# A change to a kernel

A Trainium2 kernel in Tile. Each change is traced through the code before it is run; then its result is given, and at the end why.

## The inputs

From the reference program:

~~~python
D_MODEL = 1024
BATCH = 1
SEQ = 1024
DEPTH = 1
N_HEADS = 16
N_KV_GROUPS = 2
HEADS_PER_GROUP = N_HEADS // N_KV_GROUPS
HEAD_DIM = 64
NSA_WIDTH = N_HEADS * HEAD_DIM
KV_WIDTH = N_KV_GROUPS * HEAD_DIM
CMP_BLOCK = 32
CMP_STRIDE = 16
CMP_HIDDEN = 256
SEL_BLOCK = 64
N_SELECT = 8
WINDOW = 512
Q_BLOCK = 128
CONV_WIDTH = D_MODEL
CONV_KERNEL = 31
REL_BUCKETS = 32
REL_MAX_DIST = 128
EPS = 1e-6
MASK_VALUE = -1e30
FORCE_SCORE = 1e6
IN_WIDTH = NSA_WIDTH + 6 * KV_WIDTH + 3 * N_HEADS + NSA_WIDTH + 3 * CONV_WIDTH + 2 * D_MODEL
kernel_name = "hybrid_conformer_conv_nsa_gated_block"
_first_inputs = setup_inputs
_narrow_inputs = setup_inputs
~~~

The reference program's inputs, by name, type and shape:

~~~text
x: float32 [1, 1024, 1024]
norm_in_g: float32 [1, 1024]
w_in: float32 [1, 1024, 7984]
pos_ck: float32 [1, 32, 64]
w_ck1: float32 [1, 2048, 256]
w_ck2: float32 [1, 256, 64]
pos_cv: float32 [1, 32, 64]
w_cv1: float32 [1, 2048, 256]
w_cv2: float32 [1, 256, 64]
rel_bias: float32 [32, 16]
conv_w: float32 [1, 31, 1024]
conv_b: float32 [1, 1024]
conv_ln_g: float32 [1, 1024]
conv_ln_b: float32 [1, 1024]
w_conv_proj: float32 [1, 1024, 1024]
w_nsa_proj: float32 [1, 1024, 1024]
w_out: float32 [1, 1024, 1024]
norm_f_g: float32 [1024]
~~~

## The kernel

This version passes the check below. Parts that the changes do not touch are left out, as marked.

~~~python
from contextlib import ExitStack
import concourse.bass as bass
import concourse.tile as tile
from concourse import mybir
from concourse.masks import make_identity
from concourse._compat import with_exitstack
F32 = mybir.dt.float32
F32R = mybir.dt.float32r
AF = mybir.ActivationFunctionType
ALU = mybir.AluOpType
AX = mybir.AxisListType
PSUM = bass.MemoryType.PSUM
DRAM = bass.MemoryType.DRAM
P = 128
S = 1024
D = 1024
KT = D // P
NB = S // P
HALF = 512
NH = 16
HG = 8
DK = 64
NC = 63
TAPS = 31
EPS = 1e-6
BIG = 1e30
FORCE = 1e6
GONE = -3e6
TINY = 2.0 ** -126
C_Q = 0
C_KC = 1024
C_VC = 1152
C_KS = 1280
C_VS = 1408
C_KW = 1536
C_VW = 1664
C_ZN = 1840
C_GA = 2864
C_GB = 3888
C_ZC = 4912
C_MG = 5936
K_EDGE = 0
K_ROW = 384
K_KEEP = 385
K_ADD = 449
K_COLS = 513
LOW = -1000000
@with_exitstack
def hybrid_block(ctx, tc, x, norm_in_g, w_in, pos_ck, w_ck1, w_ck2, pos_cv, w_cv1, w_cv2,
# ... lines 50 to 52 left out
    x, w_in, out = x[0], w_in[0], out[0]
    def f(ap):
        return ap.bitcast(F32)
    def sub_low(eng, low, full, high):
        eng.tensor_tensor(low, full, f(high), op=ALU.subtract)
    const = ctx.enter_context(tc.tile_pool(name="const", bufs=1))
    big = ctx.enter_context(tc.tile_pool(name="big", bufs=1))
    wp = ctx.enter_context(tc.tile_pool(name="wp", bufs=2))
    dram = ctx.enter_context(tc.tile_pool(name="dram", bufs=1, space=DRAM))
    ident = const.tile([P, P], F32, name="ident")
    make_identity(nc, ident)
    ones = const.tile([P, P], F32, name="ones")
    nc.vector.memset(ones, 1.0)
    cs = const.tile([P, K_COLS], F32, name="cs")
    gates = const.tile([P, NB, 48], F32, name="gates")
    vec = const.tile([P, KT, 40], F32, name="vec")
    V_G, V_CB, V_LG, V_LB, V_CW = 0, 1, 2, 3, 4
    kca = const.tile([P, 2, DK], F32R, name="kca")
    kcb = const.tile([P, 2, DK], F32R, name="kcb")
    vcm = const.tile([P, 2, 2, P], F32R, name="vcm")
    QD = dram.tile([2, D, S], F32, name="QD")
    KD = dram.tile([2, 2, P, S], F32, name="KD")
    VD = dram.tile([2, 2, S, 192], F32, name="VD")
    ZD = dram.tile([D, S], F32, name="ZD")
    YD = dram.tile([2, D, S], F32, name="YD")
    GD = dram.tile([2 * D, S], F32, name="GD")
    OD = dram.tile([2, D, S], F32, name="OD")
    MD = dram.tile([D, S], F32, name="MD")
    TD = dram.tile([NH, P, 384], F32, name="TD")
    KP = 4
    def load_w(src):
        raw = wp.tile([P, KP, P], F32, tag="raw", name="raw", bufs=3)
        nc.sync.dma_start(raw, src.rearrange("(k p) n -> p k n", p=P))
        return raw
    def split_w(src, kq):
        raw = load_w(src[kq * KP * P:(kq + 1) * KP * P, :])
        wh = wp.tile([P, KP, P], F32R, tag="wh", name="wh", bufs=3)
        wl = wp.tile([P, KP, P], F32R, tag="wl", name="wl", bufs=3)
        nc.scalar.activation(wh, raw, AF.Copy)
        sub_low(nc.gpsimd, wl, raw, wh)
        return wh, wl
    def mm_tile(src, acts, mk):
        pss = [mk(), mk()]
        for kq in range(KT // KP):
            wh, wl = split_w(src, kq)
            for hf in range(2):
                mh, ml = acts[0][hf], acts[1][hf]
                for k in range(KP):
                    kk = kq * KP + k
                    nc.tensor.matmul(pss[hf], wh[:, k, :], mh[:, kk, :], start=(kk == 0), stop=False)
                    nc.tensor.matmul(pss[hf], wh[:, k, :], ml[:, kk, :], start=False, stop=False)
                    nc.tensor.matmul(pss[hf], wl[:, k, :], mh[:, kk, :], start=False, stop=(kk == KT - 1))
        return pss
    def rsqrt_mean(pool, ss, n, w, tag):
        v = pool.tile([P, w], F32, tag=f"{tag}v", name=f"{tag}v")
        s = pool.tile([P, w], F32, tag=f"{tag}s", name=f"{tag}s")
        y = pool.tile([P, w], F32, tag=f"{tag}y", name=f"{tag}y")
        parts = ss if isinstance(ss, list) else [ss]
        pw = w // len(parts)
        for j, part in enumerate(parts):
# ... lines 113 to 120 left out
    def big_pair():
        return [[big.tile([P, KT, HALF], F32R, tag=f"b{part}{hf}", name="act") for hf in range(2)]
                for part in range(2)]
    hT = big_pair()
    with ExitStack() as c1:
        pp = c1.enter_context(tc.tile_pool(name="pp", bufs=8, space=PSUM))
        def bank():
            return pp.tile([P, HALF], F32, tag="mm", name="mm")
        with ExitStack() as c0:
            p0 = c0.enter_context(tc.tile_pool(name="p0", bufs=1))
            xts = []
            for t in range(NB):
                xt = p0.tile([P, D], F32, tag="xt", name="xt", bufs=8)
                (nc.sync if t % 2 == 0 else nc.scalar).dma_start(xt, x[t * P:(t + 1) * P])
                xts.append(xt)
            rows = p0.tile([P, D], F32, name="rows")
# ... lines 137 to 147 left out
            bk = p0.tile([32, 384], F32, name="bk")
            rb = p0.tile([32, NH], F32, name="rb")
# ... lines 150 to 153 left out
            tv = p0.tile([NH, 384], F32, name="tv")
# ... lines 155 to 157 left out
            for hf in range(2):
                ss = p0.tile([P, 4], F32, tag="ss", name="ss", bufs=2)
                for j in range(4):
                    sq = p0.tile([P, D], F32, tag="sq", name="sq", bufs=2)
# ... lines 162 to 173 left out
        pc = c1.enter_context(tc.tile_pool(name="pc", bufs=1, reuse_waits="tile"))
        st = c1.enter_context(tc.tile_pool(name="st", bufs=2, reuse_waits="tile"))
        cv = pc.tile([P, KT, S], F32, name="cv")
        csum = pc.tile([P, S], F32, name="csum")
# ... lines 178 to 197 left out
        def pump(n):
            while n > 0 and taps:
                try:
                    next(taps[0])
                    n -= 1
                except StopIteration:
                    taps.pop(0)
        def project(col, evac, n=6):
            for hf, ps in enumerate(mm_tile(w_in[:, col:col + P], hT, bank)):
                evac(hf, ps)
            pump(n)
        def glu_pair(c0):
            us = []
            for ct in (c0, c0 + 1):
                u = pc.tile([P, TAPS - 1 + S], F32, tag="u", name="u", bufs=3)
                nc.gpsimd.memset(u[:, 0:TAPS - 1], 0.0)
                sg = st.tile([P, S], F32, tag="sg", name="sg", bufs=2)
                def ev_b(hf, ps):
                    nc.scalar.activation(sg[:, hf * HALF:(hf + 1) * HALF], ps, AF.Sigmoid)
                def ev_a(hf, ps):
                    o = TAPS - 1 + hf * HALF
                    nc.vector.tensor_tensor(u[:, o:o + HALF], ps, sg[:, hf * HALF:(hf + 1) * HALF], op=ALU.mult)
# ... lines 220 to 224 left out
        with ExitStack() as c2:
            cp = c2.enter_context(tc.tile_pool(name="cp", bufs=1, reuse_waits="tile"))
            w2s = []
            hidT = []
            for br, (col, pos, w1, w2) in enumerate(((C_KC, pos_ck, w_ck1, w_ck2), (C_VC, pos_cv, w_cv1, w_cv2))):
                w2t = cp.tile([P, 2, DK], F32, tag="w2t", name="w2t", bufs=2)
                nc.sync.dma_start(w2t, w2[0].rearrange("(l p) n -> p l n", p=P))
                prow = cp.tile([P, P], F32, tag="prow", name="prow", bufs=2)
# ... lines 233 to 236 left out
                posT = cp.tile([P, 16], F32, tag="posT", name="posT", bufs=2)
                nc.vector.tensor_copy(posT, pt[:, 0:16])
                xg = [cp.tile([P, 512], F32, tag=f"xg{g}", name="xg") for g in range(2)]
                def ev_x(hf, ps, xg=xg):
                    for g in range(2):
                        for s in range(2):
                            src = ps[g * DK:(g + 1) * DK, :].rearrange("p (m s) -> p m s", s=2)[:, :, s]
                            nc.scalar.activation(xg[g][s * DK:(s + 1) * DK, hf * 256:(hf + 1) * 256], src, AF.Copy)
                project(col, ev_x)
                xp = cp.tile([P, 16, P], F32, tag="xp", name="xp")
# ... lines 247 to 255 left out
                for q in range(4):
                    w1t = cp.tile([P, 4, 256], F32, tag="w1t", name="w1t", bufs=2)
# ... lines 258 to 261 left out
                sgh = cp.tile([P, 256], F32, tag="sgh", name="sgh", bufs=2)
# ... lines 263 to 267 left out
                if br == 0:
                    w2d = cp.tile([P, 2, P], F32, name="w2d")
                    for e in range(2):
                        nc.vector.tensor_copy(w2d[:, :, e * DK:(e + 1) * DK], w2t)
                    ht = cp.tile([P, 2, P], F32, name="ht")
# ... lines 273 to 284 left out
                else:
                    nc.vector.memset(f(vcm), 0.0)
                    for g in range(2):
                        hv = cp.tile([P, 2, P], F32, tag="hv", name="hv", bufs=2)
                        nc.gpsimd.memset(hv, 0.0)
                        for e in range(2):
                            nc.vector.tensor_copy(
                                hv[:, :, e * DK:e * DK + NC],
                                tp[:, 0:256].rearrange("p (j c) -> p j c", j=2)[:, :, g * NC:(g + 1) * NC])
                        vp = bank()
                        for j in range(2):
                            nc.tensor.matmul(vp[:, 0:DK], hv[:, j, :], w2t[:, j, :], start=(j == 0), stop=(j == 1))
                        for e in range(2):
                            r = slice(e * DK, (e + 1) * DK)
                            h0 = e * DK
                            l0 = DK - h0
                            nc.scalar.activation(vcm[r, g, e, h0:h0 + DK], vp[r, 0:DK], AF.Copy)
                            sub_low(nc.vector, vcm[r, g, e, l0:l0 + DK], vp[r, 0:DK], vcm[r, g, e, h0:h0 + DK])
        def ev_k(br):
            def ev(hf, ps):
                kh = st.tile([P, HALF], F32R, tag="eh", name="eh", bufs=2)
                kl = st.tile([P, HALF], F32R, tag="el", name="el", bufs=2)
                nc.scalar.activation(kh, ps, AF.Copy)
                sub_low(nc.vector, kl, ps, kh)
                sl = slice(hf * HALF, (hf + 1) * HALF)
                nc.sync.dma_start(KD[br, 0, :, sl], f(kh))
                nc.sync.dma_start(KD[br, 1, :, sl], f(kl))
            return ev
# ... lines 313 to 315 left out
        with ExitStack() as c2:
            cp = c2.enter_context(tc.tile_pool(name="cpv", bufs=1, reuse_waits="tile"))
            NV = 304
            raw = cp.tile([P, KT, NV], F32, name="rawv")
            wvh = cp.tile([P, KT, NV], F32R, name="wvh")
            wvl = cp.tile([P, KT, NV], F32R, name="wvl")
# ... lines 322 to 325 left out
            for t in range(NB):
                ps = bank()
                tk = slice(t * P, (t + 1) * P)
                tq = slice(t % 4 * P, (t % 4 + 1) * P)
                for k in range(KT):
                    hh, hl = (hT[part][t // 4][:, k, tq] for part in range(2))
                    nc.tensor.matmul(ps[:, 0:NV], hh, wvh[:, k, :], start=(k == 0), stop=False)
                    nc.tensor.matmul(ps[:, 0:NV], hh, wvl[:, k, :], start=False, stop=False)
                    nc.tensor.matmul(ps[:, 0:NV], hl, wvh[:, k, :], start=False, stop=(k == KT - 1))
                nc.scalar.activation(gates[:, t, :], ps[:, 256:NV], AF.Sigmoid)
                vt = st.tile([P, 4, 192], F32R, tag="vt", name="vt", bufs=2)
                pv = ps[:, 0:256].rearrange("p (a d) -> p a d", a=4)
                nc.scalar.activation(vt[:, :, 0:DK], pv, AF.Copy)
                nc.scalar.activation(vt[:, :, 2 * DK:3 * DK], pv, AF.Copy)
                sub_low(nc.vector, vt[:, :, DK:2 * DK], pv, vt[:, :, 0:DK])
                for br in range(2):
                    for g in range(2):
                        nc.sync.dma_start(VD[g, br, tk, :], f(vt[:, 2 * br + g, :]))
                pump(2)
        glu_pair(4)
        for t in range(KT):
            if t == 4:
                glu_pair(6)
            def ev_q(hf, ps):
                qh = st.tile([P, HALF], F32R, tag="eh", name="eh", bufs=2)
                ql = st.tile([P, HALF], F32R, tag="el", name="el", bufs=2)
                nc.scalar.activation(qh, ps, AF.Copy, scale=-DK ** -0.5)
                nc.vector.scalar_tensor_tensor(ql, ps, -DK ** -0.5, f(qh), op0=ALU.mult, op1=ALU.subtract)
                sl = slice(hf * HALF, (hf + 1) * HALF)
                nc.sync.dma_start(QD[0, t * P:(t + 1) * P, sl], f(qh))
                nc.sync.dma_start(QD[1, t * P:(t + 1) * P, sl], f(ql))
            project(C_Q + t * P, ev_q)
        for t in range(KT):
            def ev_zn(hf, ps):
                zs = st.tile([P, HALF], F32, tag="zs", name="zs", bufs=2)
                nc.scalar.activation(zs, ps, AF.Sigmoid)
                nc.vector.tensor_tensor(zs, ps, zs, op=ALU.mult)
                nc.sync.dma_start(ZD[t * P:(t + 1) * P, hf * HALF:(hf + 1) * HALF], zs)
            project(C_ZN + t * P, ev_zn, 8)
        pump(10 ** 6)
        lnp = c1.enter_context(tc.tile_pool(name="lnp", bufs=1, reuse_waits="tile"))
        mu = lnp.tile([P, S], F32, name="mu")
        for hf in range(2):
# ... lines 369 to 372 left out
        vsum = lnp.tile([P, S], F32, name="vsum")
        for k in range(KT):
            nc.vector.tensor_tensor(cv[:, k, :], cv[:, k, :], mu, op=ALU.subtract)
            sq = lnp.tile([P, S], F32, tag="sq", name="sq", bufs=2) if k else vsum
# ... lines 377 to 380 left out
        for hf in range(2):
            nc.tensor.matmul(pvs[hf], ones, vsum[:, hf * HALF:(hf + 1) * HALF], start=True, stop=True)
        rs = rsqrt_mean(lnp, pvs, D, S, "l")
        for k in range(KT):
            sg = st.tile([P, S], F32, tag="sg", name="sg", bufs=2)
# ... lines 386 to 391 left out
        for t in range(KT):
            def ev_zc(hf, ps):
                sl = slice(hf * HALF, (hf + 1) * HALF)
                zs = st.tile([P, HALF], F32, tag="zs", name="zs", bufs=2)
                nc.scalar.activation(zs, ps, AF.Sigmoid)
                nc.vector.tensor_tensor(zs, ps, zs, op=ALU.mult)
                nc.vector.tensor_tensor(zs, zs, cv[:, t, sl], op=ALU.mult)
                yh = st.tile([P, HALF], F32R, tag="eh", name="eh", bufs=2)
                yl = st.tile([P, HALF], F32R, tag="el", name="el", bufs=2)
                nc.scalar.activation(yh, zs, AF.Copy)
                sub_low(nc.vector, yl, zs, yh)
                nc.sync.dma_start(YD[0, t * P:(t + 1) * P, sl], f(yh))
                nc.sync.dma_start(YD[1, t * P:(t + 1) * P, sl], f(yl))
            project(C_ZC + t * P, ev_zc)
    pf = ctx.enter_context(tc.tile_pool(name="pf", bufs=2, space=PSUM))
    def fbank():
        return pf.tile([P, HALF], F32, tag="f", name="fb")
    with ExitStack() as c3:
        psS = c3.enter_context(tc.tile_pool(name="psS", bufs=3, space=PSUM))
        psT = c3.enter_context(tc.tile_pool(name="psT", bufs=2, space=PSUM))
        psO = c3.enter_context(tc.tile_pool(name="psO", bufs=1, space=PSUM))
        gp = c3.enter_context(tc.tile_pool(name="gp", bufs=1, reuse_waits="tile"))
        ap = c3.enter_context(tc.tile_pool(name="ap", bufs=2, reuse_waits="tile"))
        sp = c3.enter_context(tc.tile_pool(name="sp", bufs=2, reuse_waits="tile"))
        def merge_gates():
            for j in range(2 * KT):
                for hf, ps in enumerate(mm_tile(w_in[:, C_MG + j * P:C_MG + (j + 1) * P], hT, fbank)):
                    sl = slice(hf * HALF, (hf + 1) * HALF)
                    mg = ap.tile([P, HALF], F32, tag="mg", name="mg", bufs=1)
                    nc.scalar.activation(mg, ps, AF.Copy)
                    nc.sync.dma_start(GD[j * P:(j + 1) * P, sl], mg)
                yield
        filler = merge_gates()
        def fill(n):
            with tc.high_priority(offset=LOW):
                for _ in range(n):
                    next(filler, None)
        for g in range(2):
            K = {}
            V = {}
            for br in range(2):
                ka = gp.tile([P, S], F32R, tag=f"ka{br}", name="ka")
                kb = gp.tile([P, S], F32R, tag=f"kb{br}", name="kb")
                for part in range(2):
                    src = KD[br, part, g * DK:(g + 1) * DK, :]
                    nc.sync.dma_start(f(ka[part * DK:(part + 1) * DK, :]), src)
                    nc.sync.dma_start(f(kb[(1 - part) * DK:(2 - part) * DK, :]), src)
                vt = gp.tile([P, NB, 192], F32R, tag=f"v{br}", name="v")
                nc.sync.dma_start(f(vt), VD[g, br].rearrange("(c p) n -> p c n", p=P))
                K[br] = (ka, kb)
                V[br] = vt
            bt = gp.tile([P, HG, 256], F32, tag="bt", name="bt")
            for h8 in range(HG):
                row = TD[g * HG + h8].rearrange("p n -> (p n)")
                nc.sync.dma_start(bt[:, h8, :], row[127:127 + P * 383].rearrange("(p n) -> p n", n=383)[:, 0:256])
            bc = gp.tile([P, HG, 72], F32, tag="bc", name="bc")
            nc.gpsimd.memset(bc[:, :, 0:56], 0.0)
            nc.gpsimd.tensor_copy(bc[:, :, 56:72], bt.rearrange("p h (e s) -> p h e s", s=16)[:, :, :, 15])
            def select(qp):
                q = sp.tile([P, HG, 256], F32R, tag="q", name="q", bufs=2)
                for part in range(2):
                    nc.sync.dma_start(
                        f(q[part * DK:(part + 1) * DK]),
                        QD[part, g * 512:(g + 1) * 512, qp * 256:(qp + 1) * 256].rearrange("(h d) n -> d h n", h=HG))
                pcs, masks = [], []
                for b in range(2):
                    i = 2 * qp + b
                    cn = 8 * i + 7
                    sc = psS.tile([P, HALF], F32, tag="s", name="sb").rearrange("p (h c) -> p h c", h=HG)
                    for h8 in range(HG):
                        lhs = q[:, h8, b * P:(b + 1) * P]
                        nc.tensor.matmul(sc[:, h8, :], lhs, kca[:, g, :], start=True, stop=False)
                        nc.tensor.matmul(sc[:, h8, :], lhs, kcb[:, g, :], start=False, stop=True)
                    lt = sp.tile([P, HG, DK], F32, tag="lt", name="lt", bufs=2)
                    pcm = sp.tile([P, HG, DK], F32, tag="pcm", name="pcm", bufs=2)
                    nc.gpsimd.memset(pcm, 0.0)
                    L = lt[:, :, 0:cn]
                    nc.vector.tensor_tensor(L, sc[:, :, 0:cn], bc[:, :, 65 - 8 * i:72], op=ALU.add)
                    mn = sp.tile([P, HG], F32, tag="mn", name="mn")
                    nc.vector.tensor_reduce(mn, L, axis=AX.X, op=ALU.min)
                    nc.vector.tensor_tensor(L, L, mn.unsqueeze(2).broadcast_to([P, HG, cn]), op=ALU.subtract)
                    nc.scalar.activation(L, L, AF.Exp, scale=-1.0)
                    sm = sp.tile([P, HG], F32, tag="sm", name="sm")
                    nc.vector.tensor_reduce(sm, L, axis=AX.X, op=ALU.add)
                    nc.vector.tensor_scalar(sm, sm, 1e-30, None, op0=ALU.max)
                    rc = sp.tile([P, HG], F32, tag="rc", name="rc")
# ... lines 478 to 480 left out
                    if i < 4:
                        rg = sp.tile([P, HG], F32, tag="rg", name="rg")
                        if i == 0:
                            nc.vector.scalar_tensor_tensor(rg, rc, cs[:, K_ROW:K_ROW + 1], gc,
                                                           op0=ALU.mult, op1=ALU.mult)
                        else:
                            nc.vector.tensor_tensor(rg, rc, gc, op=ALU.mult)
                        nc.vector.tensor_tensor(pcm[:, :, 0:cn], L, rg.unsqueeze(2).broadcast_to([P, HG, cn]), op=ALU.mult)
                    else:
                        nc.vector.tensor_tensor(L, L, rc.unsqueeze(2).broadcast_to([P, HG, cn]), op=ALU.mult)
                        nc.vector.scalar_tensor_tensor(L, L, TINY, L, op0=ALU.is_ge, op1=ALU.mult)
                        nc.gpsimd.tensor_tensor(pcm[:, :, 0:cn], L, gc.unsqueeze(2).broadcast_to([P, HG, cn]), op=ALU.mult)
                        ih = sp.tile([P, 68], F32, tag="ih", name="ih")
                        nc.gpsimd.memset(ih, 0.0)
                        nc.vector.tensor_reduce(ih[:, 1:1 + cn], L.rearrange("p h c -> p c h"), axis=AX.X, op=ALU.add)
                        im = sp.tile([P, 16], F32, tag="im", name="im")
                        nc.vector.tensor_reduce(im, ih[:, 1:65].rearrange("p (j w) -> p j w", w=4), axis=AX.X, op=ALU.add)
# ... lines 498 to 501 left out
                        m8 = sp.tile([P, 8], F32, tag="m8", name="m8")
                        nc.vector.max(m8, im)
                        rp = sp.tile([P, 16], F32, tag="rp", name="rp")
                        nc.vector.match_replace(rp, m8, im, GONE)
                        msk = sp.tile([P, 16], F32, tag="msk", name="msk", bufs=4)
                        nc.vector.tensor_scalar(msk, rp, 0.5 * (GONE - FORCE), BIG, op0=ALU.is_gt, op1=ALU.mult)
                    pcs.append(pcm)
                    masks.append(msk)
                pch, pcl = [], []
                for hp2 in range(2):
                    tp = psT.tile([P, HALF], F32, tag="t", name="tb")
                    for hq in range(2):
                        hp = 2 * hp2 + hq
                        for b in range(2):
                            nc.tensor.transpose(tp[:, (2 * hq + b) * P:(2 * hq + b + 1) * P],
                                                pcs[b][:, 2 * hp:2 * hp + 2, :].rearrange("p h c -> p (h c)"), ident)
                    th = sp.tile([P, HALF], F32R, tag="pch", name="pch", bufs=3)
                    tl = sp.tile([P, HALF], F32R, tag="pcl", name="pcl", bufs=3)
# ... lines 520 to 524 left out
            def scores(q, h8, b, qp, br, msk):
# ... lines 526 to 532 left out
                elif n == 640:
                    cuts = [384, 256]
                else:
                    cuts = [HALF, n - HALF]
                pt = ap.tile([P, S if br == 0 else 640], F32, tag=f"p{br}", name="p", bufs=3)
                ac = ap.tile([P, 4], F32, tag="ac", name="ac", bufs=8)
                lhs = q[:, h8, b * P:(b + 1) * P]
                pieces = []
                o = 0
                for w in cuts:
                    s = psS.tile([P, HALF], F32, tag="s", name="sb")
                    ks = slice(first * P + o, first * P + o + w)
                    nc.tensor.matmul(s[:, 0:w], lhs, ka[:, ks], start=True, stop=False)
                    nc.tensor.matmul(s[:, 0:w], lhs, kb[:, ks], start=False, stop=True)
                    fw = min(max(far - o, 0), w)
                    if fw:
# ... lines 549 to 555 left out
                    if fw < w:
                        if br == 0 and i >= 4:
                            cm = ap.tile([P, P], F32, tag="cm", name="cm", bufs=3)
# ... lines 559 to 576 left out
            def softmax(parts, h8, qp, br):
                sm = ap.tile([P, 2], F32, tag="smx", name="smx", bufs=4)
                rc = ap.tile([P, 2], F32, tag="rcx", name="rcx", bufs=4)
                for b, (pt, n, mn) in enumerate(parts):
                    nc.scalar.activation(pt[:, 0:n], pt[:, 0:n], AF.Exp, bias=mn, scale=-1.0, accum_out=sm[:, b:b + 1])
                nc.vector.tensor_scalar(sm, sm, 1e-30, None, op0=ALU.max)
                nc.vector.reciprocal(rc, sm)
                gcol = (1 + br) * NH + g * HG + h8
                for b, (pt, n, mn) in enumerate(parts):
                    nc.gpsimd.tensor_scalar(pt[:, 0:n], pt[:, 0:n], rc[:, b:b + 1],
                                            gates[:, 2 * qp + b, gcol:gcol + 1], op0=ALU.mult, op1=ALU.mult)
            def weigh(O, parts, e, qp, br, last):
                lo = [0 if br == 0 else max(0, 2 * qp + b - 4) for b in range(2)]
                units = []
                for c in range(lo[0], 2 * qp + 2):
                    bs = [b for b in range(2) if lo[b] <= c <= 2 * qp + b]
                    units.append((c, bs))
                units.sort(key=lambda u: len(u[1]))
                banks, cur, used = [], [], 0
                for u in units:
                    if used + len(u[1]) > 4:
                        banks.append(cur)
                        cur, used = [], 0
                    cur.append((u, used))
                    used += len(u[1])
                banks.append(cur)
                for bi, bk in enumerate(banks):
                    tp = psT.tile([P, HALF], F32, tag="t", name="tb")
                    w = 0
                    for (c, bs), o in bk:
                        for j, b in enumerate(bs):
                            k0 = (c - lo[b]) * P
                            nc.tensor.transpose(tp[:, (o + j) * P:(o + j + 1) * P], parts[b][0][:, k0:k0 + P], ident)
                        w = (o + len(bs)) * P
                    th = ap.tile([P, HALF], F32R, tag="th", name="th", bufs=2)
                    tl = ap.tile([P, HALF], F32R, tag="tl", name="tl", bufs=2)
                    nc.scalar.activation(th[:, 0:w], tp[:, 0:w], AF.Copy)
                    sub_low(nc.vector, tl[:, 0:w], tp[:, 0:w], th[:, 0:w])
                    for ui, ((c, bs), o) in enumerate(bk):
                        lhs = V[br][:, c, e * DK:e * DK + P]
                        dst = O[:, e * 256 + bs[0] * P:e * 256 + (bs[-1] + 1) * P]
                        sl = slice(o * P, (o + len(bs)) * P)
                        end = last and bi == len(banks) - 1 and ui == len(bk) - 1
                        nc.tensor.matmul(dst, lhs, th[:, sl], start=False, stop=False)
                        nc.tensor.matmul(dst, lhs, tl[:, sl], start=False, stop=end)
            def attend(qp, sel):
                q, masks, pch, pcl = sel
                for hp in range(HG // 2):
                    fr = slice(g * 512 + hp * P, g * 512 + (hp + 1) * P)
                    tk = slice(qp * 256, (qp + 1) * 256)
                    zt = ap.tile([P, 256], F32, tag="zt", name="zt", bufs=2)
                    nc.sync.dma_start(zt, ZD[fr, tk])
                    O = psO.tile([P, HALF], F32, tag="o", name="ob")
                    for e in range(2):
                        h8 = 2 * hp + e
                        parts = {}
                        for br in (1, 0):
                            parts[br] = [scores(q, h8, b, qp, br, masks[b]) for b in range(2)]
                            softmax(parts[br], h8, qp, br)
                        sl = slice((hp % 2) * 256, (hp % 2 + 1) * 256)
                        dst = O[:, e * 256:(e + 1) * 256]
                        nc.tensor.matmul(dst, vcm[:, g, e, :], pch[hp // 2][:, sl], start=True, stop=False)
                        nc.tensor.matmul(dst, vcm[:, g, e, :], pcl[hp // 2][:, sl], start=False, stop=False)
                        weigh(O, parts[1], e, qp, 1, False)
                        weigh(O, parts[0], e, qp, 0, True)
                    ot = ap.tile([P, 256], F32, tag="ot", name="ot", bufs=2)
                    lo, hi = slice(0, DK), slice(DK, P)
                    nc.scalar.activation(ot[lo], O[hi, 0:256], AF.Copy)
                    nc.scalar.activation(ot[hi], O[lo, 256:512], AF.Copy)
                    nc.vector.tensor_tensor(ot[lo], O[lo, 0:256], ot[lo], op=ALU.add)
                    nc.vector.tensor_tensor(ot[hi], O[hi, 256:512], ot[hi], op=ALU.add)
                    nc.gpsimd.tensor_tensor(ot, ot, zt, op=ALU.mult)
                    oh = ap.tile([P, 256], F32R, tag="oh", name="oh", bufs=2)
                    ol = ap.tile([P, 256], F32R, tag="ol", name="ol", bufs=2)
                    nc.scalar.activation(oh, ot, AF.Copy)
                    sub_low(nc.gpsimd, ol, ot, oh)
                    nc.sync.dma_start(OD[0, fr, tk], f(oh))
                    nc.sync.dma_start(OD[1, fr, tk], f(ol))
                    if hp % 2:
                        fill(1)
            order = [0, 1, 2, 3]
            sels = {order[0]: select(order[0])}
            for n, qp in enumerate(order):
                if n + 1 < len(order):
                    sels[order[n + 1]] = select(order[n + 1])
                attend(qp, sels.pop(qp))
        fill(10 ** 3)
    ctx.enter_context(tc.high_priority(offset=2 * LOW))
    def load_big(src):
        acts = big_pair()
        for part in range(2):
            for hf in range(2):
                for q in range(2):
                    nc.sync.dma_start(
                        f(acts[part][hf][:, 4 * q:4 * q + 4, :]),
                        src[part, q * HALF:(q + 1) * HALF, hf * HALF:(hf + 1) * HALF].rearrange("(k p) n -> p k n", p=P))
        return acts
    ep = ctx.enter_context(tc.tile_pool(name="ep", bufs=2, reuse_waits="tile"))
    pe = ctx.enter_context(tc.tile_pool(name="pe", bufs=6, space=PSUM, reuse_waits="tile"))
    def ebank():
        return pe.tile([P, HALF], F32, tag="e", name="eb")
    ya = load_big(YD)
    for t in range(KT):
        for hf, ps in enumerate(mm_tile(w_conv_proj[0][:, t * P:(t + 1) * P], ya, ebank)):
            sl = slice(hf * HALF, (hf + 1) * HALF)
            gt = ep.tile([P, HALF], F32, tag="gt", name="gt", bufs=2)
            nc.sync.dma_start(gt, GD[t * P:(t + 1) * P, sl])
            nc.scalar.activation(gt, gt, AF.Sigmoid)
            mt = ep.tile([P, HALF], F32, tag="mt", name="mt", bufs=2)
            nc.vector.tensor_tensor(mt, ps, gt, op=ALU.mult)
            nc.sync.dma_start(MD[t * P:(t + 1) * P, sl], mt)
    oa = load_big(OD)
    mgh = ep.tile([P, KT, S], F32R, name="mgh", bufs=1)
    mgl = ep.tile([P, KT, S], F32R, name="mgl", bufs=1)
    for t in range(KT):
        for hf, ps in enumerate(mm_tile(w_nsa_proj[0][:, t * P:(t + 1) * P], oa, ebank)):
            sl = slice(hf * HALF, (hf + 1) * HALF)
            gt = ep.tile([P, HALF], F32, tag="gt", name="gt", bufs=2)
            nc.sync.dma_start(gt, GD[D + t * P:D + (t + 1) * P, sl])
            nc.scalar.activation(gt, gt, AF.Sigmoid)
            mt = ep.tile([P, HALF], F32, tag="mt", name="mt", bufs=2)
            nc.sync.dma_start(mt, MD[t * P:(t + 1) * P, sl])
            nc.vector.tensor_tensor(gt, ps, gt, op=ALU.mult)
            nc.vector.tensor_tensor(gt, gt, mt, op=ALU.add)
            nc.scalar.activation(mgh[:, t, sl], gt, AF.Copy)
            sub_low(nc.vector, mgl[:, t, sl], gt, mgh[:, t, sl])
    gf = ep.tile([P, D], F32, name="gf", bufs=1)
    nc.sync.dma_start(gf, norm_f_g.unsqueeze(0).broadcast_to([P, D]))
    x0 = big.tile([P, NB, HALF], F32, tag="b01", name="x0")
    ss = ep.tile([P, NB, 2], F32, name="ss", bufs=1)
    for dh in range(2):
        tg = ep if dh == 0 else big
        woh = tg.tile([P, KT, HALF], F32R, tag="woh" if dh == 0 else "b00", name="woh", bufs=1)
        wol = tg.tile([P, KT, HALF], F32R, tag="wol" if dh == 0 else "b10", name="wol", bufs=1)
# ... lines 711 to 718 left out
        for t in range(NB):
            tk = slice(t * P, (t + 1) * P)
            ds_ = slice(dh * HALF, (dh + 1) * HALF)
            xt = ep.tile([P, HALF], F32, tag="gt", name="xr", bufs=2)
            nc.sync.dma_start(xt, x[tk, ds_])
            ps = ebank()
            for k in range(KT):
                nc.tensor.matmul(ps, mgh[:, k, tk], woh[:, k, :], start=(k == 0), stop=False)
                nc.tensor.matmul(ps, mgh[:, k, tk], wol[:, k, :], start=False, stop=False)
                nc.tensor.matmul(ps, mgl[:, k, tk], woh[:, k, :], start=False, stop=(k == KT - 1))
            sq = ep.tile([P, HALF], F32, tag="mt", name="sq", bufs=2)
            dst = x0[:, t, :] if dh == 0 else xt
            nc.vector.tensor_tensor(dst, ps, xt, op=ALU.add)
            nc.scalar.activation(sq, dst, AF.Square, accum_out=ss[:, t, dh:dh + 1])
            if dh:
                s1 = ep.tile([P, 1], F32, tag="s1", name="s1")
                nc.vector.tensor_tensor(s1, ss[:, t, 0:1], ss[:, t, 1:2], op=ALU.add)
                r = rsqrt_mean(ep, s1, D, 1, "f")
                ot = ep.tile([P, D], F32, tag="ot", name="ot", bufs=2)
# ... lines 738 to 763 left out
_INS = ["x", "norm_in_g", "w_in", "pos_ck", "w_ck1", "w_ck2", "pos_cv", "w_cv1", "w_cv2", "rel_bias", "conv_w",
        "conv_b", "conv_ln_g", "conv_ln_b", "w_conv_proj", "w_nsa_proj", "w_out", "norm_f_g"]
def kernel(**inputs):
# ... lines 767 to 775 left out
    for name, a in given.items():
        arrays[f"in_{name}_dram"] = a
        args.append(nc.dram_tensor(f"in_{name}_dram", a.shape, _mybir.dt.from_np(a.dtype), kind="ExternalInput").ap())
    args.append(nc.dram_tensor("out_0_dram", (1, S, D), F32, kind="ExternalOutput").ap())
# ... lines 780 to 784 left out
~~~

## The check

Each version is built for the chip and then run in the instruction-level simulator with its race detector on. The run must end, and the outputs must be finite and agree with the reference within bounds. A version can fail by a data race, a semaphore race, a deadlock, NaN or inf, wrong values, a read of memory that it has not written, or a refusal by the build. The simulator fills memory that was never written with NaN and refuses most reads of bytes that still belong to an earlier tile. Tile gives a tile its slot at its first write; tiles of one tag take their slots in the order in which the code first writes them, while other ready work may be reordered; a deadlock over slots is found when the kernel is built. The race detector takes semaphore waits and drains, with what follows from them, as order. Queue order serves between TensorE's matmuls and transposes, except in the row-tile case below; on another engine it does not order a compute instruction's write after an earlier compute instruction's read, whatever the distance. It also counts as data races, when nothing orders them, two engines on one PSUM bank and 32-partition quadrant, reads included; two matmuls from different row tiles of one tiling mode into one bank and quadrant; and two Pool instructions in which different Q7 cores both read or both write the same 16 partitions, the cores being counted from each operand's start partition. A wait on an engine's compute instruction covers its earlier compute instructions. Most reads of SBUF or PSUM bytes last written under another tensor's name are refused, padding included.

## Change 1, to the kernel above

~~~diff
--- before.py
+++ after.py
@@ -91,6 +91,17 @@
         nc.scalar.activation(wh, raw, AF.Copy)
         sub_low(nc.gpsimd, wl, raw, wh)
         return wh, wl
+    def mm_seq(src, acts, mk):
+        ws = [split_w(src, kq) for kq in range(KT // KP)]
+        for hf in range(2):
+            ps = mk()
+            mh, ml = acts[0][hf], acts[1][hf]
+            for kk in range(KT):
+                (wh, wl), k = ws[kk // KP], kk % KP
+                nc.tensor.matmul(ps, wh[:, k, :], mh[:, kk, :], start=(kk == 0), stop=False)
+                nc.tensor.matmul(ps, wh[:, k, :], ml[:, kk, :], start=False, stop=False)
+                nc.tensor.matmul(ps, wl[:, k, :], mh[:, kk, :], start=False, stop=(kk == KT - 1))
+            yield hf, ps
     def mm_tile(src, acts, mk):
         pss = [mk(), mk()]
         for kq in range(KT // KP):
@@ -403,21 +414,22 @@
                 nc.sync.dma_start(YD[0, t * P:(t + 1) * P, sl], f(yh))
                 nc.sync.dma_start(YD[1, t * P:(t + 1) * P, sl], f(yl))
             project(C_ZC + t * P, ev_zc)
-    pf = ctx.enter_context(tc.tile_pool(name="pf", bufs=2, space=PSUM))
+    pf = ctx.enter_context(tc.tile_pool(name="pf", bufs=1, space=PSUM))
+    ev = ctx.enter_context(tc.tile_pool(name="ev", bufs=2, reuse_waits="tile"))
     def fbank():
         return pf.tile([P, HALF], F32, tag="f", name="fb")
     with ExitStack() as c3:
         psS = c3.enter_context(tc.tile_pool(name="psS", bufs=3, space=PSUM))
-        psT = c3.enter_context(tc.tile_pool(name="psT", bufs=2, space=PSUM))
+        psT = c3.enter_context(tc.tile_pool(name="psT", bufs=3, space=PSUM))
         psO = c3.enter_context(tc.tile_pool(name="psO", bufs=1, space=PSUM))
         gp = c3.enter_context(tc.tile_pool(name="gp", bufs=1, reuse_waits="tile"))
         ap = c3.enter_context(tc.tile_pool(name="ap", bufs=2, reuse_waits="tile"))
         sp = c3.enter_context(tc.tile_pool(name="sp", bufs=2, reuse_waits="tile"))
         def merge_gates():
             for j in range(2 * KT):
-                for hf, ps in enumerate(mm_tile(w_in[:, C_MG + j * P:C_MG + (j + 1) * P], hT, fbank)):
+                for hf, ps in mm_seq(w_in[:, C_MG + j * P:C_MG + (j + 1) * P], hT, fbank):
                     sl = slice(hf * HALF, (hf + 1) * HALF)
-                    mg = ap.tile([P, HALF], F32, tag="mg", name="mg", bufs=1)
+                    mg = ev.tile([P, HALF], F32, tag="ev", name="mg")
                     nc.scalar.activation(mg, ps, AF.Copy)
                     nc.sync.dma_start(GD[j * P:(j + 1) * P, sl], mg)
                 yield
@@ -426,6 +438,7 @@
             with tc.high_priority(offset=LOW):
                 for _ in range(n):
                     next(filler, None)
+        fill(2 * KT)
         for g in range(2):
             K = {}
             V = {}
@@ -448,23 +461,26 @@
             nc.gpsimd.memset(bc[:, :, 0:56], 0.0)
             nc.gpsimd.tensor_copy(bc[:, :, 56:72], bt.rearrange("p h (e s) -> p h e s", s=16)[:, :, :, 15])
             def select(qp):
-                q = sp.tile([P, HG, 256], F32R, tag="q", name="q", bufs=2)
-                for part in range(2):
-                    nc.sync.dma_start(
-                        f(q[part * DK:(part + 1) * DK]),
-                        QD[part, g * 512:(g + 1) * 512, qp * 256:(qp + 1) * 256].rearrange("(h d) n -> d h n", h=HG))
+                q = []
+                for hp in range(HG // 2):
+                    qt = sp.tile([P, 2, 256], F32R, tag="q", name="q", bufs=6)
+                    for part in range(2):
+                        r0 = g * 512 + hp * P
+                        nc.sync.dma_start(
+                            f(qt[part * DK:(part + 1) * DK]),
+                            QD[part, r0:r0 + P, qp * 256:(qp + 1) * 256].rearrange("(h d) n -> d h n", h=2))
+                    q += [qt[:, 0, :], qt[:, 1, :]]
                 pcs, masks = [], []
                 for b in range(2):
                     i = 2 * qp + b
                     cn = 8 * i + 7
                     sc = psS.tile([P, HALF], F32, tag="s", name="sb").rearrange("p (h c) -> p h c", h=HG)
                     for h8 in range(HG):
-                        lhs = q[:, h8, b * P:(b + 1) * P]
+                        lhs = q[h8][:, b * P:(b + 1) * P]
                         nc.tensor.matmul(sc[:, h8, :], lhs, kca[:, g, :], start=True, stop=False)
                         nc.tensor.matmul(sc[:, h8, :], lhs, kcb[:, g, :], start=False, stop=True)
-                    lt = sp.tile([P, HG, DK], F32, tag="lt", name="lt", bufs=2)
-                    pcm = sp.tile([P, HG, DK], F32, tag="pcm", name="pcm", bufs=2)
-                    nc.gpsimd.memset(pcm, 0.0)
+                    lt = sp.tile([P, HG, DK], F32, tag="lt", name="lt", bufs=3)
+                    nc.gpsimd.memset(lt[:, :, cn:DK], 0.0)
                     L = lt[:, :, 0:cn]
                     nc.vector.tensor_tensor(L, sc[:, :, 0:cn], bc[:, :, 65 - 8 * i:72], op=ALU.add)
                     mn = sp.tile([P, HG], F32, tag="mn", name="mn")
@@ -485,14 +501,14 @@
                                                            op0=ALU.mult, op1=ALU.mult)
                         else:
                             nc.vector.tensor_tensor(rg, rc, gc, op=ALU.mult)
-                        nc.vector.tensor_tensor(pcm[:, :, 0:cn], L, rg.unsqueeze(2).broadcast_to([P, HG, cn]), op=ALU.mult)
+                        nc.vector.tensor_tensor(L, L, rg.unsqueeze(2).broadcast_to([P, HG, cn]), op=ALU.mult)
                     else:
                         nc.vector.tensor_tensor(L, L, rc.unsqueeze(2).broadcast_to([P, HG, cn]), op=ALU.mult)
                         nc.vector.scalar_tensor_tensor(L, L, TINY, L, op0=ALU.is_ge, op1=ALU.mult)
-                        nc.gpsimd.tensor_tensor(pcm[:, :, 0:cn], L, gc.unsqueeze(2).broadcast_to([P, HG, cn]), op=ALU.mult)
                         ih = sp.tile([P, 68], F32, tag="ih", name="ih")
                         nc.gpsimd.memset(ih, 0.0)
                         nc.vector.tensor_reduce(ih[:, 1:1 + cn], L.rearrange("p h c -> p c h"), axis=AX.X, op=ALU.add)
+                        nc.gpsimd.tensor_tensor(L, L, gc.unsqueeze(2).broadcast_to([P, HG, cn]), op=ALU.mult)
                         im = sp.tile([P, 16], F32, tag="im", name="im")
                         nc.vector.tensor_reduce(im, ih[:, 1:65].rearrange("p (j w) -> p j w", w=4), axis=AX.X, op=ALU.add)
                         nc.vector.tensor_tensor(im, im, ih[:, 0:64].rearrange("p (j w) -> p j w", w=4)[:, :, 0], op=ALU.add)
@@ -505,7 +521,7 @@
                         nc.vector.match_replace(rp, m8, im, GONE)
                         msk = sp.tile([P, 16], F32, tag="msk", name="msk", bufs=4)
                         nc.vector.tensor_scalar(msk, rp, 0.5 * (GONE - FORCE), BIG, op0=ALU.is_gt, op1=ALU.mult)
-                    pcs.append(pcm)
+                    pcs.append(lt)
                     masks.append(msk)
                 pch, pcl = [], []
                 for hp2 in range(2):
@@ -534,9 +550,9 @@
                     cuts = [384, 256]
                 else:
                     cuts = [HALF, n - HALF]
-                pt = ap.tile([P, S if br == 0 else 640], F32, tag=f"p{br}", name="p", bufs=3)
+                pt = ap.tile([P, S if br == 0 else 640], F32, tag=f"p{br}", name="p", bufs=4)
                 ac = ap.tile([P, 4], F32, tag="ac", name="ac", bufs=8)
-                lhs = q[:, h8, b * P:(b + 1) * P]
+                lhs = q[h8][:, b * P:(b + 1) * P]
                 pieces = []
                 o = 0
                 for w in cuts:
@@ -608,8 +624,8 @@
                             k0 = (c - lo[b]) * P
                             nc.tensor.transpose(tp[:, (o + j) * P:(o + j + 1) * P], parts[b][0][:, k0:k0 + P], ident)
                         w = (o + len(bs)) * P
-                    th = ap.tile([P, HALF], F32R, tag="th", name="th", bufs=2)
-                    tl = ap.tile([P, HALF], F32R, tag="tl", name="tl", bufs=2)
+                    th = ap.tile([P, HALF], F32R, tag="th", name="th", bufs=3)
+                    tl = ap.tile([P, HALF], F32R, tag="tl", name="tl", bufs=3)
                     nc.scalar.activation(th[:, 0:w], tp[:, 0:w], AF.Copy)
                     sub_low(nc.vector, tl[:, 0:w], tp[:, 0:w], th[:, 0:w])
                     for ui, ((c, bs), o) in enumerate(bk):
@@ -639,28 +655,25 @@
                         nc.tensor.matmul(dst, vcm[:, g, e, :], pcl[hp // 2][:, sl], start=False, stop=False)
                         weigh(O, parts[1], e, qp, 1, False)
                         weigh(O, parts[0], e, qp, 0, True)
-                    ot = ap.tile([P, 256], F32, tag="ot", name="ot", bufs=2)
+                    ot = ap.tile([P, 256], F32, tag="ot", name="ot", bufs=1)
                     lo, hi = slice(0, DK), slice(DK, P)
                     nc.scalar.activation(ot[lo], O[hi, 0:256], AF.Copy)
                     nc.scalar.activation(ot[hi], O[lo, 256:512], AF.Copy)
                     nc.vector.tensor_tensor(ot[lo], O[lo, 0:256], ot[lo], op=ALU.add)
                     nc.vector.tensor_tensor(ot[hi], O[hi, 256:512], ot[hi], op=ALU.add)
                     nc.gpsimd.tensor_tensor(ot, ot, zt, op=ALU.mult)
-                    oh = ap.tile([P, 256], F32R, tag="oh", name="oh", bufs=2)
-                    ol = ap.tile([P, 256], F32R, tag="ol", name="ol", bufs=2)
+                    oh = ap.tile([P, 256], F32R, tag="oh", name="oh", bufs=1)
+                    ol = ap.tile([P, 256], F32R, tag="ol", name="ol", bufs=1)
                     nc.scalar.activation(oh, ot, AF.Copy)
                     sub_low(nc.gpsimd, ol, ot, oh)
                     nc.sync.dma_start(OD[0, fr, tk], f(oh))
                     nc.sync.dma_start(OD[1, fr, tk], f(ol))
-                    if hp % 2:
-                        fill(1)
             order = [0, 1, 2, 3]
             sels = {order[0]: select(order[0])}
             for n, qp in enumerate(order):
                 if n + 1 < len(order):
                     sels[order[n + 1]] = select(order[n + 1])
                 attend(qp, sels.pop(qp))
-        fill(10 ** 3)
     ctx.enter_context(tc.high_priority(offset=2 * LOW))
     def load_big(src):
         acts = big_pair()
@@ -671,20 +684,20 @@
                         f(acts[part][hf][:, 4 * q:4 * q + 4, :]),
                         src[part, q * HALF:(q + 1) * HALF, hf * HALF:(hf + 1) * HALF].rearrange("(k p) n -> p k n", p=P))
         return acts
+    ya = load_big(YD)
+    for t in range(KT):
+        for hf, ps in mm_seq(w_conv_proj[0][:, t * P:(t + 1) * P], ya, fbank):
+            sl = slice(hf * HALF, (hf + 1) * HALF)
+            gt = ev.tile([P, HALF], F32, tag="ev", name="gt")
+            nc.sync.dma_start(gt, GD[t * P:(t + 1) * P, sl])
+            nc.scalar.activation(gt, gt, AF.Sigmoid)
+            mt = ev.tile([P, HALF], F32, tag="ev", name="mt")
+            nc.vector.tensor_tensor(mt, ps, gt, op=ALU.mult)
+            nc.sync.dma_start(MD[t * P:(t + 1) * P, sl], mt)
     ep = ctx.enter_context(tc.tile_pool(name="ep", bufs=2, reuse_waits="tile"))
-    pe = ctx.enter_context(tc.tile_pool(name="pe", bufs=6, space=PSUM, reuse_waits="tile"))
+    pe = ctx.enter_context(tc.tile_pool(name="pe", bufs=7, space=PSUM, reuse_waits="tile"))
     def ebank():
         return pe.tile([P, HALF], F32, tag="e", name="eb")
-    ya = load_big(YD)
-    for t in range(KT):
-        for hf, ps in enumerate(mm_tile(w_conv_proj[0][:, t * P:(t + 1) * P], ya, ebank)):
-            sl = slice(hf * HALF, (hf + 1) * HALF)
-            gt = ep.tile([P, HALF], F32, tag="gt", name="gt", bufs=2)
-            nc.sync.dma_start(gt, GD[t * P:(t + 1) * P, sl])
-            nc.scalar.activation(gt, gt, AF.Sigmoid)
-            mt = ep.tile([P, HALF], F32, tag="mt", name="mt", bufs=2)
-            nc.vector.tensor_tensor(mt, ps, gt, op=ALU.mult)
-            nc.sync.dma_start(MD[t * P:(t + 1) * P, sl], mt)
     oa = load_big(OD)
     mgh = ep.tile([P, KT, S], F32R, name="mgh", bufs=1)
     mgl = ep.tile([P, KT, S], F32R, name="mgl", bufs=1)
~~~

### Trace

1. Hunks in order.
- `mm_seq`: both `split_w` quarters first, then one PSUM tile per half, yielded.
- `pf` 2→1 bank, new SBUF pool `ev` (2 slots), `psT` 2→3; `merge_gates` uses `mm_seq` and tag `ev`.
- `fill(2 * KT)` before the `g` loop.
- `q` becomes four `[P, 2, 256]` tiles, tag `q`, `bufs=6`; `pcm` is removed; `lt` gets 3 slots and a tail memset.
- The gate multiplies go in place on `L`; the GpSimd one moves after the `ih` reduce.
- `pcs.append(lt)`.
- `pt` 3→4 slots; `lhs = q[h8][...]`.
- `th`, `tl` 2→3.
- `ot`, `oh`, `ol` 2→1; the later `fill` calls are removed.
- The conv projection uses `mm_seq`, `fbank` and `ev`, ahead of `ep`; `pe` 6→7.

2. PSUM banks. Inside `c3`: pf 1 + psS 3 + psT 3 + psO 1 = 8. Tail: pf 1 + pe 7 = 8. The Trainium skill (PSUM — Partial Sum Buffer) gives 8 banks of 2 KiB per partition, and each `[P, HALF]` F32 tile is 2 KiB. Both sums fit exactly.

3. `mm_seq` slots. KT // KP = 2, so one call holds two `raw`, two `wh`, two `wl`, against `bufs=3`. Call j+1 takes the third slot for quarter 0. Its quarter 1 needs the slot of call j's quarter 0, last read in half 1 at kk=3. That matmul needs the single bank, freed by half 0's `activation(mg, ps, AF.Copy)`, which the generator traces before the next `mk()`. Does anything there depend on call j+1? The `mg` slot is freed by an earlier `GD` store only, so the chain points backwards. Flags: `start=(kk == 0)` on the first of 24 matmuls, `stop` at kk=7; kk=4 gives `ws[1]`, k=0, matching `kq * KP + k`.

4. `fill(16)`. `merge_gates` yields once per j, for j=0..15, so 16 calls trace every `GD` row 0..2047, both halves. The last `GD` store precedes the 16th `yield`. Removing `fill(10 ** 3)` drops no work. `hT` is written before, and `ya` reuses tags `b00..b11` only after these reads release them.

5. New `q` indices. For g=1, hp=3: r0 = 512 + 384 = 896, rows 896..1023, split as h=2, d=64, onto partitions part*64..+63. `q[2*hp]` and `q[2*hp+1]` are heads 6 and 7 of the group, the rows the old `q[:, 6]`, `q[:, 7]` held. Both parts are written, so all 128 partitions hold data. `lhs` is `[128, 128]` F32R.

6. Slots of tag `q`: can six slots carry the lookahead? Code order: select(0), select(1), attend(0), select(2), attend(1), select(3), attend(2), attend(3).
- select(0) takes slots 1–4 (tiles A0..A3). select(1) takes 5 and 6 for B0, B1. B2 needs A0's release, B3 needs A1's.
- A0 is last read by `scores` in attend(0), hp=0 (h8=0,1); A1 at hp=1.
- A0 is therefore freed only by matmuls written later in the code than select(1). Before the change `bufs=2` held both whole tiles, and select(2)'s slot was freed by attend(0), which precedes it.

7. Can attend(0) run ahead of select(1)? Ready work may be reordered, but tiles of one tag are first written in code order. Tag `s` of `psS` is shared:
- `sc = psS.tile([P, HALF], F32, tag="s", ...)` in `select`, two per call;
- `s = psS.tile([P, HALF], F32, tag="s", ...)` in `scores`.
Order of tag `s` tiles: T0, T1 (select 0), T2, T3 (select 1, b=0 and b=1), then T4 onward (attend 0). There are three slots.
- T2's first write is the h8=0 matmul, reading B0: it can start, and takes the third slot. T0 and T1 are released after `tensor_tensor(L, sc[:, :, 0:cn], ...)`.
- T3's first write is also h8=0, reading B0 columns 128..255. It takes a freed slot.
- T2 and T3 then stall at h8=4, which reads B2. They hold two slots.
- T4 may be first written after T3's first write. The third slot is free once T0 and T1 are released, and each `scores` tile is released by its own evacuation. So tag `s` alone leaves attend(0) one slot to cycle through, provided the scheduler interleaves. No cycle is proved here.

8. The other shared tag is `t` of `psT`:
- `tp = psT.tile([P, HALF], F32, tag="t", ...)` in `select`, two per call;
- the same tag in `weigh`.
Order: U0, U1 (select 0), U2, U3 (select 1), U4 onward (attend 0's `weigh`).
- U2's first write is the transpose of `pcs[0][:, 0:2, :]`, now `lt` of select(1), b=0. That `lt` is finished by ops over all eight heads: `tensor_tensor(L, sc[:, :, 0:cn], ...)` reads `sc` heads 4..7, which need B2 and B3.
- So U4 comes after U2, after B2 and B3, after the release of A0 and A1.
Do A0 and A1 release without any `weigh`? Their last readers are `scores` matmuls for h8=0..3, which must proceed with no `weigh` done.

9. What `scores` holds until `weigh`: `pt`, tags `p0` and `p1`, `bufs=4`. Each head makes two `p1` tiles (b=0,1) and two `p0` tiles. They are last read by the transposes `parts[b][0][:, k0:k0 + P]` in `weigh`.
- h8=0 and h8=1 take 4 slots of `p1` and 4 of `p0`: exactly full. All their score matmuls run, so A0 is released and B2 loads.
- B3 needs A1, read by h8=2 and h8=3. For qp=0 each `scores` call makes at least one `s` tile: eight or more over those two heads.
- Their evacuation needs a fifth `p1` tile, hence `weigh` of h8=0, hence U4. The evacuating lines are left out (`scores`, 549–576). The printed lines show `pt` is the only wide SBUF result returned and is read by `softmax`, so the scores land there.
- Without `pt`, an `s` tile is never released. T2 and T3 hold two slots, awaiting B3. One matmul pair of h8=2 fills the third, and the rest cannot start.
- Cycle: B3 → release of A1 → scores h8=2,3 → `pt` slot → `weigh` h8=0 → U4 → U2 first written → `lt` of select(1) → `sc` h8=6 → B3.
`pt` at 4 slots frees one `q` tile ahead; two are needed. The cycle stands on every schedule, at g=0, qp=0.

10. `lt` in place. The memset covers columns cn..63 (i=0: 7..63; i=7: 63..63), and `L` covers 0..cn-1, so the transposes read written bytes. The `ih` reduce reads `L` before the gate multiply in program order, keeping the ungated importance; Tile tracks that write-after-read from tile history. GpSimd's operands are SBUF and start at partition 0.

11. Tag `ev` in the tail: `gt` and `mt` take the two slots per trip; the next `gt` waits for the multiply, the next `mt` for the `MD` store. Both are earlier work. `ot`, `oh`, `ol` at one slot each only serialize on earlier work.

12. SBUF: `q` shrinks 16→12 KiB, `pcm` and `lt` 8→6, `pt` grows 6.5, `th`/`tl` 4, `ot`/`oh`/`ol` shrink 3, `mg` 2 leaves, `ev` 4 arrives: about +3.5 KiB. The total cannot be formed from printed lines.

13. Weighing. The slot cycle of step 9 holds on every schedule and is found at the build. A refusal for space is possible only. The forecast is a deadlock over the `q`, `p` and `t` tags.

Verdict before the run: it deadlocks (chance of passing: 14 in 100).

### Result

The version was refused by the build.

~~~text
ValueError: Not enough space for pool "sp" with 31.375 kb per partition, max_allocated=0 in MemoryType.SB. There was 29.8125 kb per partition left
  Pool allocated at kernel.py:427
  line 794, in kernel: hybrid_block(tc, *args)
~~~

## Trying a fix

Pool "sp" needs 31.375 KiB per partition, 29.8125 are left: 1.5625 short. In `sp`, `q` takes 12, `lt` 6, `pch` and `pcl` 12. Ahead of it `ap` grew by 5.5 net and `ev` took 4. The fourth `pt` slot, 4 + 2.5, sets it off.

Two further faults would follow. Step 9's cycle starts with B2 and B3 lacking slots: two live selections need eight `q` tiles, not six. In the tail, printed `ep` tags total 116 KiB and printed `const`, `big` and `wp` about 90.8; with `ev` still open that passes the roughly 208 usable.

A repair can supply eight `q` slots, pay for them, and release `ev` before `ep`. Three `pt` slots free 6.5, enough; `lt`, `th` and `tl` keep their gain.

~~~diff
--- before.py
+++ after.py
@@ -416,5 +416,6 @@
             project(C_ZC + t * P, ev_zc)
     pf = ctx.enter_context(tc.tile_pool(name="pf", bufs=1, space=PSUM))
-    ev = ctx.enter_context(tc.tile_pool(name="ev", bufs=2, reuse_waits="tile"))
+    cev = ExitStack()
+    ev = cev.enter_context(tc.tile_pool(name="ev", bufs=2, reuse_waits="tile"))
     def fbank():
         return pf.tile([P, HALF], F32, tag="f", name="fb")
@@ -464,5 +465,5 @@
                 q = []
                 for hp in range(HG // 2):
-                    qt = sp.tile([P, 2, 256], F32R, tag="q", name="q", bufs=6)
+                    qt = sp.tile([P, 2, 256], F32R, tag="q", name="q", bufs=8)
                     for part in range(2):
                         r0 = g * 512 + hp * P
@@ -551,5 +552,5 @@
                 else:
                     cuts = [HALF, n - HALF]
-                pt = ap.tile([P, S if br == 0 else 640], F32, tag=f"p{br}", name="p", bufs=4)
+                pt = ap.tile([P, S if br == 0 else 640], F32, tag=f"p{br}", name="p", bufs=3)
                 ac = ap.tile([P, 4], F32, tag="ac", name="ac", bufs=8)
                 lhs = q[h8][:, b * P:(b + 1) * P]
@@ -695,4 +696,5 @@
             nc.vector.tensor_tensor(mt, ps, gt, op=ALU.mult)
             nc.sync.dma_start(MD[t * P:(t + 1) * P, sl], mt)
+    cev.close()
     ep = ctx.enter_context(tc.tile_pool(name="ep", bufs=2, reuse_waits="tile"))
     pe = ctx.enter_context(tc.tile_pool(name="pe", bufs=7, space=PSUM, reuse_waits="tile"))
~~~

`sp` rises to 35.375 KiB and the room left for it to 36.3125, so it fits by 0.9375. Eight `q` slots hold two selections, and each later `q` tile waits only for an `attend` written before it. `cev.close()` gives `ep` the room it had before the change. What remains is the mid-kernel close of a pool while `high_priority` is open, and a deadlock through `pch`, whose three slots already passed. A pass is likely. Chance of passing: 82 in 100.

The patched version passed the check.

The run confirms that the patched version builds and passes; it was not run on a chip. The patch cures the fault and gives up the fourth `pt` slot of the change and the 4 KiB that six `q` slots had saved. The fourth `pt` slot does not set the refusal off alone: it is one growth among several, and the 4 KiB of the third `th` and `tl` slots is also more than the shortfall. The two added `q` slots and `cev.close()` were not tested alone, so neither the slot cycle nor the tail overflow is shown by a run. The slot cycle also rests on left-out lines of `scores`, which are taken to write the scores into `pt`. The sum for the tail counts printed tiles alone.

## Why change 1 failed

A pool must fit in the SBUF that the open pools leave. The build's message applies this rule, and the Trainium skill (SBUF — State Buffer) gives about 208 KiB usable per partition. Before the change the printed tiles summed to 205.91 KiB, and the same limit left 1.94 to spare. That margin protected these lines; the change's net growth of 3.5 exceeds it.

On a chip. The build refuses this version, so no program exists and nothing reaches a chip.

The trace in hindsight. Step 12 went wrong. Its growth, "about +3.5 KiB", is right, but "The total cannot be formed from printed lines" stops short: the exact total needs the lines left out, but a lower bound that settles the question can be formed. The printed tiles of `const`, `big`, `wp`, `ev`, `gp`, `ap` and `sp` sum to 209.41 KiB after the change. Unprinted tiles could only add to that, so the lower bound already passed the roughly 208 KiB usable.

Step 13 then called the refusal "possible only" and ranked the deadlock first. The refusal was certain, and the message shows it was met first.

The slot cycle of steps 6 to 9 over `q`, `p0`/`p1` and `t` was never reached by a run. It is consistent with the printed code. The patched version does not have it: `bufs=8` holds the four `q` tiles of each of two `select` calls, even with `pt` back at three slots.

Step 11 looked at the slots of `ev` in the tail but not at its space beside `ep`. The printed tiles put that sum over the limit too, and the patched version closes `ev` first.

To carry over. When a change adds an SBUF pool or raises `bufs`, sum the printed tiles of every pool open at the fullest point, as a lower bound, against the roughly 208 KiB usable. A net growth figure says nothing until the old headroom is known.
